# A change to a kernel

A Trainium2 kernel in raw Bass. Each change is traced through the code before it is run; then its result is given, and at the end why.

## The inputs

From the reference program:

~~~python
D_MODEL = 2048
BATCH = 1
SEQ = 256
DEPTH = 1
D_A = D_MODEL // 2
HEAD_SIZE = 64
N_HEADS_A = D_A // HEAD_SIZE
LORA_W = 64
LORA_A = 64
D_B = D_MODEL // 2
CONV_GROUPS = 16
CONV_WIDTH = 3
N_BRANCH = 2
RMS_EPS = 1e-6
GN_EPS = 64e-5
COLS_A = 3 * D_A + LORA_W + LORA_A
OFF_ZA = COLS_A
OFF_B = OFF_ZA + D_A
OFF_GATE = OFF_B + 4 * D_B
N_IN = OFF_GATE + N_BRANCH * D_MODEL
D_MIX = D_MODEL
D_HYENA = D_MIX // 2
D_ATTN = D_MIX - D_HYENA
N_DIFF_HEADS = 8
DIFF_HEAD_DIM = D_ATTN // (2 * N_DIFF_HEADS)
VAL_DIM = 2 * DIFF_HEAD_DIM
D_QK = 2 * N_DIFF_HEADS * DIFF_HEAD_DIM
D_IN = 3 * D_HYENA + 2 * D_QK + N_DIFF_HEADS * VAL_DIM
ROT_DIM = DIFF_HEAD_DIM // 4
ROPE_THETA = 500000.0
Q_BLOCK = 128
HYENA_ORDER = 2
SHORT_CONV = 3
FILTER_EMB = 33
FILTER_HIDDEN = 64
N_DIRS = 2
DECAY_TARGET = 1e-2
FAST_DECAY_PCT = 0.3
SLOW_DECAY_PCT = 1.5
MIN_DECAY = math.log(DECAY_TARGET) / SLOW_DECAY_PCT
MAX_DECAY = math.log(DECAY_TARGET) / FAST_DECAY_PCT
D_FF = 5632
LN_EPS = 1e-5
def setup_inputs(seed=0):
    out = dict(first_inputs(seed))
    for name, value in second_inputs(seed + 1).items():
        if name != "x":
            out[name + "_2"] = value
    return out
def setup_inputs(seed=0):
    import zlib
    import numpy as np
    out = dict(_drawn_inputs(seed))
    spreads = {}
    factors = {'ada_b': 3.705,
     'post_gain': 3.101,
     'w2': 3.316,
     'k_k': 8.0,
     'k_a': 3.841,
     'lnx_gain': 5.289,
     'lnx_bias': 8.0,
     'hyena_norm_g_2': 3.64,
     'lambda_q1_2': 4.078,
     'lambda_k1_2': 8.0,
     'lambda_k2_2': 8.0,
     'subln_g_2': 4.487,
     'ln2_b_2': 2.816,
     'ln3_b_2': 2.87}
    for name, (base, spread) in spreads.items():
        noise = np.random.default_rng([zlib.crc32(name.encode()), seed]).standard_normal(out[name].shape)
        drawn = base * np.exp(spread * noise) if base else spread * noise
        out[name] = __import__('jax').numpy.asarray(drawn.astype(out[name].dtype))
    for name, factor in factors.items():
        out[name] = (out[name] * factor).astype(out[name].dtype)
    return out
~~~

## The kernel

This version passes the check below. Parts that the changes do not touch are left out, as marked.

~~~python
from contextlib import ExitStack
import math
import numpy as np
import concourse.bass as bass
from concourse import mybir
F32 = mybir.dt.float32
F32R = mybir.dt.float32r
ALU = mybir.AluOpType
ACT = mybir.ActivationFunctionType
AX = mybir.AxisListType
ds = bass.ds
P = 128
T = 256
TT = T // P
D = 2048
KT = D // P
NB = 512
DA = 1024
HP = DA // P
LORA = 64
COLS_A = 3 * DA + 2 * LORA
OFF_ZA = COLS_A
OFF_B = OFF_ZA + DA
OFF_ZB = OFF_B + 3 * DA
OFF_GATE = OFF_B + 4 * DA
N_IN = OFF_GATE + 2 * D
# ... lines 27 to 29 left out
RMS_EPS = 1e-6
# ... lines 31 to 41 left out
H_LORA = 0
H_FIRST = H_LORA + 2
H_IN = H_FIRST + 16
IN_BLOCKS = (N_IN - 2 * LORA) // NB
H_PAB = H_IN + 8 * (IN_BLOCKS - 2)
# ... lines 47 to 55 left out
B_FIRST = 1
B_IN = B_FIRST + 2
B_PAB = B_IN + IN_BLOCKS - 2
B_OUT = B_PAB + 8
# ... lines 60 to 65 stand in the diff
B_FFN2 = B_OUT2 + 8
def build(nc, A, out):
    ctx = ExitStack()
    with ctx:
        def sb(name, shape, dt=F32):
            return ctx.enter_context(nc.sbuf_tensor(name, shape, dt))
        def sem(name):
            return ctx.enter_context(nc.semaphore(name))
# ... lines 74 to 81 left out
        ones = sb("ones", [P, P])
        small = sb("small", [P, 128])
        arena = sb("arena", [P, 25600])
        ps = ctx.enter_context(nc.psum_tensor("ps", [P, 8, NB], F32))
        def at(off, *dims):
            v = arena[:, off:off + math.prod(dims)]
            if len(dims) == 1:
                return v
            names = " ".join("abcd"[:len(dims)])
            return v.rearrange(f"p ({names}) -> p {names}", **dict(zip("abcd", dims)))
        def acc(block):
            b = 2 * (block % 2)
            return ps[:, b:b + 2, :]
        def tp(n):
            return ps[:, 4 + n, :]
        XRES = at(0, TT, D)
        SRC = at(4096, TT, D)
        SUM = at(8192, TT, D)
# ... lines 100 to 103 left out
        y_cat = nc.dram_tensor("y_cat", [T, D], F32).ap()
        filt = nc.dram_tensor("filt", [2, 2, P, 4 * NB], F32).ap()
        mod_gate = nc.dram_tensor("mod_gate", [1, D], F32).ap()
        hy_out = nc.dram_tensor("hy_out", [T, DA], F32).ap()
        def wait_alone(eng, semaphore, value):
            eng.wait_ge(s_ones, 1)
# ... lines 110 to 124 left out
        stg_ready = sem("stg_ready")
        stg_out = [sem(f"stg_out{n}") for n in range(2)]
        s_const = sem("s_const")
        s_rows = sem("s_rows")
# ... lines 129 to 134 stand in the diff
        mod_cols = sem("mod_cols")
        mod_row = sem("mod_row")
        mod_row_sb = sem("mod_row_sb")
        mod_stored = sem("mod_stored")
        mod_scale = sem("mod_scale")
        x_in = sem("x_in")
# ... lines 141 to 147 left out
        f_sd0 = sem("f_sd0")
# ... lines 149 to 151 left out
        f_st = sem("f_st")
        zero_rows = sem("zero_rows")
        zero_st = sem("zero_st")
        def load_chunk(sp, i, per, h, src):
            slot = h // 2 % 4
# ... lines 157 to 163 stand in the diff
            if h >= H_END:
                return
            slot = h // 2 % 4
            if h % 2 == 0:
# ... lines 168 to 170 left out
            act.activation(whi[:, h % 4, :], raw[:, slot, h % 2 * 2 * NB:(h % 2 + 1) * 2 * NB], ACT.Copy)\
               .then_inc(hi_ready, 1)
        def split_lo(dve, i, per, h):
            if h >= H_END:
                return
            dve.wait_ge(hi_ready, i * per + (h + 1))
            dve.tensor_tensor(wlo[:, h % 4, :], raw[:, h // 2 % 4, h % 2 * 2 * NB:(h % 2 + 1) * 2 * NB],
                              whi[:, h % 4, :].bitcast(F32), ALU.subtract).then_inc(lo_ready, 1)
        def products(pe, i, per, h, xh, xl, banks, first, last, cols=NB, part=None):
# ... lines 180 to 185 left out
            for k in ks:
                for t in range(TT):
                    ts = slice(t * P, (t + 1) * P)
                    dst = banks[:, t, 0:cols]
                    pe.matmul(dst, xh[:, k, ts], hi[:, k, :], start=first and k == 0, stop=False)
# ... lines 191 to 200 left out
        def transpose_group(pe, n, src, k):
            if n >= 4:
                pe.wait_ge(tp_lo, n - 3)
            for j in range(2):
                for t in range(TT):
                    mm = pe.transpose(tp(n % 4)[:, j * T + t * P:j * T + (t + 1) * P],
                                      src[:, t, (k + j) * P:(k + j + 1) * P], ident[:, :])
            mm.then_inc(tp_ready, 1)
        def take_hi(act, n, k):
            act.wait_ge(tp_ready, n + 1)
            act.activation(ahi[:, k:k + 2, :], tp(n % 4).rearrange("p (k t) -> p k t", k=2), ACT.Copy)\
# ... lines 212 to 216 left out
        G_H, G_Y, G_M, G_X1 = 0, 8, 16, 24
        G_FFN1 = 32
        G_X2 = G_FFN1 + 2 * FB
# ... lines 220 to 228 stand in the diff
        HFB = at(15360, 2, TT, NB)
        SD = at(17408, 2, TT, NB)
        KST = at(19456, 4, NB)
# ... lines 232 to 238 left out
        CACT = at(22664, 32)
        MODC = at(22696, 32)
        GROW = at(22728, 2048)
        HTMP = at(24776, 2, T)
        COEF = small[:, 0:32]
        STATS = small[:, 64:112].rearrange("p (t s v) -> p t s v", t=TT, s=4)
        MV = small[:, 112:116].rearrange("p (t v) -> p t v", t=TT)
        MSQ = small[:, 116:118]
        RSTD = small[:, 118:120]
        RTMP = small[:, 120:122]
        ada_w = A["ada_w"].rearrange("(k p) n -> p k n", p=P)
        w_in = A["w_in"].rearrange("(k p) n -> p k n", p=P)
        wk = {n: A[n].rearrange("(k p) n -> p k n", p=P) for n in
              ("p_a", "p_b", "w_out", "ffn1_w_gate_2", "ffn1_w_up_2", "ffn1_w_down_2", "w_in_2", "w_out_2",
               "ffn2_w_gate_2", "ffn2_w_up_2", "ffn2_w_down_2")}
        HY = 3 * DA
        block = ctx.enter_context(nc.Block())
        @block.sync
        def _(sp):
            sp.dma_start(ident[:, :], A["ident"]).then_inc(s_const, 16)
            sp.dma_start(ROWS[0:16, :], A["c"].rearrange("a (k p) -> (a k) p", p=P)).then_inc(s_rows, 16)
# ... lines 260 to 266 stand in the diff
                  .then_inc(ada_in[n % 4], 16)
            load_chunk(sp, 0, 0, H_LORA, w_in[:, :, 3 * DA:3 * DA + P])
            def load_block(i, per, h, w, col):
                for q in range(4):
                    load_chunk(sp, i, per, h + 2 * q, w[:, 4 * q:4 * q + 4, ds(col, NB)])
            for b in range(2):
                load_block(0, 0, H_FIRST + 8 * b, w_in, b * NB)
            with sp.Fori(0, 2) as i:
                for b in range(2):
                    load_block(i, 16, H_IN + 8 * b, w_in, i * (2 * NB) + (2 + b) * NB)
            with sp.Fori(0, 9) as i:
                for b in range(2):
                    load_block(i, 16, H_IN + 32 + 8 * b, w_in, i * (2 * NB) + (OFF_ZA + b * NB))
            with sp.Fori(0, 4) as i:
                for n, w in enumerate(("p_b", "p_a")):
                    for q in range(2):
                        load_chunk(sp, i, 8, H_PAB + 4 * n + 2 * q, wk[w][:, 4 * q:4 * q + 4, ds(i * NB, NB)])
            with sp.Fori(0, 2) as i:
                for b in range(2):
                    load_block(i, 16, H_OUT + 8 * b, wk["w_out"], i * (2 * NB) + b * NB)
            def load_ffn(h0, gate, up, down):
                load_block(0, 0, h0, wk[gate], 0)
                load_block(0, 0, h0 + 8, wk[up], 0)
                with sp.Fori(0, FB - 1) as i:
                    load_block(i, 24, h0 + 16, wk[gate], i * NB + NB)
                    load_block(i, 24, h0 + 24, wk[up], i * NB + NB)
                    for n in range(4):
                        load_chunk(sp, i, 24, h0 + 32 + 2 * n, wk[down][:, ds(i * 4, 4), n * NB:(n + 1) * NB])
                for n in range(4):
                    load_chunk(sp, 0, 0, h0 + 24 * FB - 8 + 2 * n,
                               wk[down][:, 4 * FB - 4:4 * FB, n * NB:(n + 1) * NB])
            load_ffn(H_FFN1, "ffn1_w_gate_2", "ffn1_w_up_2", "ffn1_w_down_2")
            with sp.Fori(0, 2) as i:
# ... lines 300 to 303 left out
            for part in range(2):
                with sp.Fori(0, 2) as i:
                    for b in range(2):
                        for q in range(2):
                            k = 8 * part + 4 * q
                            load_chunk(sp, i, 8, H_OUT2 + 16 * part + 4 * b + 2 * q,
                                       wk["w_out_2"][:, k:k + 4, ds(i * (2 * NB) + b * NB, NB)])
# ... lines 311 to 404 left out
        YB = at(22144, TT, DA)
        YA = at(4096, TT, DA)
# ... lines 407 to 409 left out
        GB = at(R5, 3, D)
# ... lines 411 to 413 left out
        NG = at(R5 + 4096, 2, D)
        AQ = at(8192, TT, DA)
        AK = at(10240, TT, DA)
        AV = SRC[:, :, DA:D]
# ... lines 418 to 424 left out
        HG = at(24576, DA)
# ... lines 426 to 434 left out
        AO2 = at(22528, TT, DA)
# ... lines 436 to 440 left out
        def _(pool):
            pool.memset(ones[:, :], 1.0).then_inc(s_ones, 1)
            for dst, src in ((ZT[0:33, :], A["hy_zt"]), (FW[0:33, 0, :], A["filt_w1_2"]),
                             (FW[0:64, 1, :], A["filt_w2_2"]), (FW[0:64, 2, :], A["filt_w3_2"]),
                             (FCOL[0:64, 0:4], A["filt_cols"]), (WOF[0:64, :], A["filt_w_out_2"]),
                             (FC, A["dft"][0].rearrange("(t p) f -> p t f", p=P)),
                             (FS, A["dft"][1].rearrange("(t p) f -> p t f", p=P)),
                             (BROW[0:1, :, :], A["hyena_bias_2"].rearrange("(a n) c -> a n c", a=1))):
                pool.dma_start(dst, src).then_inc(f_in, 16)
            for r in range(2):
# ... lines 451 to 456 stand in the diff
                    if u:
                        pool.wait_ge(f_sd0, u)
                    for d in range(2):
                        pool.dma_start(DEC[:, d], A["hy_decay"][d].rearrange("(t p) n -> p t n", p=P)
# ... lines 461 to 482 stand in the diff
            for a, w in enumerate((LIN[:, 0], LIN[:, 1])):
                pool.dma_start(w, tokens(proj1[2 - a:T + 2 - a, 3 * DA:3 * DA + P])).then_inc(w_lora, 16)
            pool.dma_start(MUL, A["mu_lora"].rearrange("a n -> (a n)").partition_broadcast(P)).then_inc(w_lora, 16)
            pool.dma_start(MASKS, A["masks"]).then_inc(w_kin, 16)
            def load_pair(i, p):
                for a, w in enumerate((CUR[p % 2], PRV[p % 2])):
                    for t in range(TT):
                        pool.dma_start(w[:, t], proj1[2 - a + t * P:2 - a + (t + 1) * P, 0:3 * DA]
                                       .rearrange("r (q n) -> r q n", q=3)[:, :, ds(i * (2 * P) + p * P, P)])\
                            .then_inc(w_in_s[p % 2], 16)
                pool.dma_start(PRM[p % 2], A["wkv_rows"][:, ds(i * (2 * P) + p * P, P)].partition_broadcast(P))\
                    .then_inc(w_in_s[p % 2], 16)
                pool.dma_start(WA[p % 2][0:LORA + 1], A["lora_w"].rearrange("a k n -> k a n")
                               [:, :, ds(i * (2 * P) + p * P, P)]).then_inc(w_in_s[p % 2], 16)
# ... lines 497 to 504 left out
            def load_conv(c, ns):
                def cols(back, off):
                    return tokens(proj1[2 - back:T + 2 - back, off + c * P:off + (c + 1) * P])
                for n in ns:
                    if n < 3:
                        pool.dma_start(CG[:, n], cols(n, OFF_B + DA)).then_inc(cv_in, 16)
                        pool.dma_start(HB[:, n], cols(n, OFF_B + 2 * DA)).then_inc(cv_in, 16)
                    else:
                        pool.dma_start(ZB, cols(0, OFF_ZB)).then_inc(cv_in, 16)
                        pool.dma_start(BG, cols(0, OFF_B)).then_inc(cv_in, 16)
                        pool.dma_start(CW, A["conv_w"][:, c * P:(c + 1) * P].partition_broadcast(P))\
                            .then_inc(cv_in, 16)
            def conv(c, step):
# ... lines 518 to 532 left out
                else:
# ... lines 534 to 537 left out
                    pool.dma_start(tokens(y_cat)[:, :, DA + c * P:DA + (c + 1) * P], CY).then_inc(cv_out, 16)
            def pair(i, p, c=None):
# ... lines 540 to 543 left out
                pool.dma_start(ZA, p1[:, :, ds(i * (2 * P) + (OFF_ZA + p * P), P)]).then_inc(w_za, 16)
                for lv in range(5):
# ... lines 546 to 552 left out
                    if lv == 2:
                        store_block(i, 2, 9 + 2 * p, B_IN + 6 + 2 * p,
                                    p1[:, :, ds(i * (4 * NB) + (OFF_ZA + (2 + 2 * p) * NB), NB)])
# ... lines 556 to 565 left out
                if not more:
                    pool.wait_ge(cv_out, 16 * 8)
                    pool.dma_start(YB, tokens(y_cat)[:, :, DA:D]).then_inc(yb_in, 16)
                wait_alone(pool, w_yo, i * 2 + (p + 2))
                pool.dma_start(tokens(y_cat)[:, :, ds(i * (2 * P) + p * P, P)],
                               YS.rearrange("p (t h) n -> p t (h n)", t=TT)).then_inc(w_st, 16)
                if c is not None and more:
                    load_conv(c + 2, range(4))
                store_block(i, 2, 10 + 2 * p, B_IN + 7 + 2 * p,
                            p1[:, :, ds(i * (4 * NB) + (OFF_ZA + (3 + 2 * p) * NB), NB)])
# ... lines 576 to 585 stand in the diff
            pool.wait_ge(stg_out[1], 16 * 8)
            pool.wait_ge(stg_out[0], 16 * 9)
            load_conv(0, range(4))
            for j in range(HP // 2, HP):
                pair(j // 2, j % 2, 2 * j - HP)
            pool.wait_ge(w_st, 16 * HP)
            pool.dma_start(YA, tokens(y_cat)[:, :, 0:DA]).then_inc(ya_in, 16)
            pool.wait_ge(stg_out[0], 16 * 13)
            pool.wait_ge(stg_out[1], 16 * 12)
            pool.sem_inc(m_done, 1)
            with pool.Fori(0, 4) as i:
                wait_alone(pool, m_done, i + 1)
# ... lines 598 to 604 stand in the diff
            def norm_rows(n, g, b):
                if n:
                    pool.wait_ge(x_done, 2 * n)
                for j, name in enumerate((g, b)):
                    pool.dma_start(NG[:, j], rows(A[name][0], P)).then_inc(n_bc, 16)
            pool.wait_ge(x1_done, 2)
            pool.memset(SUM, 0.0).then_inc(ff_zero, 1)
            norm_rows(0, "ln1_g_2", "ln1_b_2")
            p2 = tokens(proj2[1:T + 1, :])
            with pool.Fori(0, 2) as i:
                for b in range(2):
                    store_block(i, 1, 25 + b, B_IN2 + b, p2[:, :, ds(i * (2 * NB) + b * NB, NB)])
            def load_input(u):
                if u:
                    pool.wait_ge(hy_z, u)
                off = u % 3 * DA + u // 3 * NB
                pool.dma_start(HW, A["hyena_rows"][:, off:off + NB].partition_broadcast(P)).then_inc(hy_in, 16)
# ... lines 622 to 633 left out
            store_block(0, 0, 29, B_HY, p2[:, :, 4 * NB:5 * NB])
            pool.wait_ge(stg_out[1], 16 * (12 + 3))
            load_input(2)
            store_block(0, 0, 30, B_HY + 1, p2[:, :, 5 * NB:6 * NB])
            load_spectrum(0)
            pool.wait_ge(stg_out[0], 16 * (13 + 3))
            for n in range(4):
                pool.dma_start(TAB[:, n], A["dft"][n].rearrange("(t p) f -> p t f", p=P)).then_inc(hy_tab, 16)
            pool.dma_start(HG, rows(A["hyena_norm_g_2"][0], P)).then_inc(hy_tab, 16)
# ... lines 643 to 649 left out
            pool.dma_start(ROPE, A["rope"].rearrange("a (t p) f -> p a t f", p=P)).then_inc(at_in, 16)
            pool.dma_start(LAM, A["lambdas"].partition_broadcast(P)).then_inc(at_in, 16)
            pool.dma_start(SUBG, rows(A["subln_g_2"][0], P)).then_inc(at_in, 16)
# ... lines 653 to 655 left out
            pool.memset(SUM, 0.0).then_inc(ff_zero, 1)
# ... lines 657 to 661 left out
            for st, n in ((f_st, 64), (zero_rows, 64), (mod_stored, 16)):
                pool.wait_ge(st, n)
        @block.scalar
        def _(act):
            act.wait_ge(rows_t, 1)
            act.activation(CACT[:, 16:32], tp(0)[:, 0:16], ACT.Sigmoid).then_inc(c_sig, 1)
            for n in range(3):
                act.wait_ge(f_arg, n + 1)
                act.activation((H1, H2, H1)[n][0:64, :], KST[0:64, 0, 0:T], ACT.Sin).then_inc(f_sin, 1)
            for u in range(4):
                act.wait_ge(f_k, u + 1)
# ... lines 673 to 681 stand in the diff
                act.wait_ge(tp_ready, G_H + g + 1)
                for j in range(2):
                    k = 2 * g + j
# ... lines 685 to 687 left out
            def stage(i, per, h_end, s, blk, cols=NB):
# ... lines 689 to 691 left out
                act.activation(STG[:, s % 2, :, 0:cols], acc(blk)[:, :, 0:cols], ACT.Copy)\
# ... lines 693 to 699 left out
            for b in range(2):
                split_hi_block(0, 0, H_FIRST + 8 * b)
                stage(0, 0, H_FIRST + 8 * b + 8, 1 + b, B_FIRST + b)
            with act.Fori(0, 2) as i:
                for b in range(2):
                    split_hi_block(i, 16, H_IN + 8 * b)
                    stage(i, 16, H_IN + 8 * b + 8, 3 + b, B_IN + b)
# ... lines 707 to 712 stand in the diff
                    if b and q == 2:
                        act.wait_ge(w_lorat, 1)
                        act.activation(LORAW[0:LORA, :], tp(0)[0:LORA, 0:T], ACT.Copy).then_inc(w_loras, 1)
                        act.activation(LORAA[0:LORA, :], tp(1)[0:LORA, 0:T], ACT.Copy).then_inc(w_loras, 1)
                stage(0, 0, H_IN + 32 + 8 * b + 8, 7 + b, B_IN + 4 + b)
# ... lines 718 to 721 left out
            def pair(i, p, conv):
                h0, s0, blk = H_IN + 48 + 16 * p, 9 + 2 * p, B_IN + 6 + 2 * p
# ... lines 724 to 735 left out
                for t in range(TT):
                    act.wait_ge(w_t4p, i * 4 + (2 * p + t + 1))
                    act.activation(T4[:, t].rearrange("p a n -> p (a n)"), tp(2 + t), ACT.Copy).then_inc(w_t4, 1)
# ... lines 739 to 742 left out
                for lv in range(5):
# ... lines 744 to 746 left out
                    act.activation(UU.rearrange("p u n -> p (u n)"), tp(0), ACT.Copy).then_inc(w_ue, 1)
                    split(8 + lv)
                act.wait_ge(w_w1, i * 2 + (p + 1))
                act.activation(W1S.rearrange("p u n -> p (u n)"), tp(0)[:, 0:T], ACT.Copy)
                act.activation(AEF.rearrange("p t n -> p (t n)"), tp(1)[:, 0:T], ACT.Copy).then_inc(w_w1e, 1)
# ... lines 752 to 759 left out
                act.activation(YS.rearrange("p (t h) n -> p t h n", t=TT),
                               ps[:, 4:6, 0:P].rearrange("p h (t n) -> p t h n", t=TT), ACT.Copy)\
                   .then_inc(w_ye, 1)
                stage(i, 32, h0 + 16, s0 + 1, blk + 1)
            with act.Fori(0, HP // 4) as i:
                for p in range(2):
                    pair(i, p, False)
            with act.Fori(0, HP // 4) as i:
# ... lines 768 to 771 left out
            def gate_columns(i, first):
                for q in range(4):
                    split_hi(act, i, 8, H_PAB + q + 3)
                if first:
# ... lines 776 to 782 left out
            with act.Fori(1, 4) as i:
# ... lines 784 to 786 left out
            def sum_blocks(h, blk):
                with act.Fori(0, 2) as i:
                    for b in range(2):
                        split_hi_block(i, 16, h + 8 * b)
                        act.wait_ge(half_done, i * 16 + (h + 8 * b + 8))
                        act.activation(SUM[:, :, ds(i * (2 * NB) + b * NB, NB)], acc(blk + b), ACT.Copy)\
# ... lines 793 to 795 left out
            for t in range(TT):
                act.activation(SRC[:, t, :], SUM[:, t, :], ACT.Square, accum_out=MSQ[:, t:t + 1]).then_inc(o_sq, 1)
            for g in range(8):
                take_hi(act, G_X1 + g, 2 * g)
            def hidden_hi(i, g):
                for j in range(2):
                    act.wait_ge(tp_ready, i * 2 + (g + j + 1))
                    act.activation(ghi[:, 2 * j:2 * j + 2, :], tp(j).rearrange("p (k t) -> p k t", k=2), ACT.Copy)\
                       .then_inc(tp_hi, 1)
            def ffn(h0, blk, g0):
# ... lines 806 to 812 left out
                with act.Fori(0, FB - 1) as i:
# ... lines 814 to 820 left out
            with act.Fori(0, 2) as i:
# ... lines 822 to 827 left out
            for b in range(2, 8):
# ... lines 829 to 832 left out
                act.activation((AV, AQ, AK)[b // 2 - 1][:, :, b % 2 * NB:(b % 2 + 1) * NB], acc(B_HY + b), ACT.Copy)\
# ... lines 834 to 836 left out
            def splits(m, end):
                for h in range(m, end):
                    split_hi(act, 0, 0, H_OUT2 + h + 3)
            def upper_sum(n):
                act.wait_ge(half_done, H_OUT2 + 4 * n + 4)
                act.activation(SUM[:, :, n * NB:(n + 1) * NB], acc(B_OUT2 + n), ACT.Copy)\
# ... lines 843 to 846 left out
            for h in range(8):
                act.wait_ge(at_tp, h + 1)
                act.activation(QT[:, h, :], tp(h % 4)[:, 0:T], ACT.Copy)
                act.activation(KTT[:, h, :], tp(h % 4)[:, T:2 * T], ACT.Copy).then_inc(at_tps, 1)
# ... lines 851 to 865 left out
            for h in range(8):
                act.wait_ge(at_wt, h + 1)
                act.activation(WT2, tp(2).rearrange("p (k q) -> p k q", k=2), ACT.Copy).then_inc(at_wts, 1)
# ... lines 869 to 872 left out
                act.activation(AO[:, :, h * P:(h + 1) * P], tp(3)[:, 0:T].rearrange("p (t n) -> p t n", t=TT),
                               ACT.Copy).then_inc(at_oe, 1)
# ... lines 875 to 880 left out
            with act.Fori(0, 2) as i:
# ... lines 882 to 887 left out
        def _(pe):
# ... lines 889 to 892 left out
            pe.matmul(tp(1)[0:64, 0:T], FW[0:33, 0, :], ZT[0:33, :], start=True, stop=True).then_inc(f_mlp, 1)
            for n, src in ((1, H1), (2, H2)):
                pe.wait_ge(f_sin, n)
# ... lines 896 to 902 stand in the diff
                for d in range(2):
                    for t in range(TT):
                        col = n * 2 * DA + d * DA + cb * NB
# ... lines 906 to 911 stand in the diff
                for part, tab in enumerate((FC, FS)):
                    for m in range(2):
                        for t in range(TT):
# ... lines 915 to 931 stand in the diff
            pe.wait_ge(tp_lo, G_H + 8)
            pe.wait_ge(mod_scale, 1)
            products(pe, 0, 0, 0, ahi[:, 0:8, :], alo[:, 0:8, :], acc(B_LORA), True, False, P)
            products(pe, 0, 0, 1, ahi[:, 8:16, :], alo[:, 8:16, :], acc(B_LORA), False, True, P)
            for b in range(2):
                block_2048(pe, 0, 0, H_FIRST + 8 * b, 0, B_FIRST + b)
            with pe.Fori(0, 2) as i:
                for b in range(2):
                    block_2048(pe, i, 16, H_IN + 8 * b, 2, B_IN + b)
            for b in range(2):
                pe.wait_ge(acc_free[(B_IN + b) % 2], (B_IN + 4 + b) // 2)
# ... lines 943 to 949 stand in the diff
                            mm = pe.transpose(tp(1)[0:LORA, t * P:(t + 1) * P], LIN[:, 0, t, LORA:P], ident[:, :])
                        mm.then_inc(w_lorat, 1)
            pe.wait_ge(w_loras, 3)
            pe.wait_ge(w_kin, 16)
            with pe.Fori(0, HP // 2) as i:
                for p in range(2):
                    h0, blk, V = H_IN + 48 + 16 * p, B_IN + 6 + 2 * p, CUR[p][:, :, 2, :]
# ... lines 957 to 962 left out
                    def parts(n, end):
                        for m in range(n, end):
# ... lines 965 to 1087 left out
            with pe.Fori(1, 4) as i:
# ... lines 1089 to 1094 left out
            with pe.Fori(0, 2) as i:
# ... lines 1096 to 1101 left out
            def ffn(h0, blk, g0):
# ... lines 1103 to 1122 left out
                with pe.Fori(0, FB - 1) as i:
# ... lines 1124 to 1133 left out
            with pe.Fori(0, 2) as i:
                for b in range(2):
                    block_2048(pe, i, 16, H_IN2 + 8 * b, 2, B_IN2 + b)
            def halves(n, end):
                for m in range(n, end):
# ... lines 1139 to 1171 left out
            def upper(n, end):
                for m in range(n, end):
# ... lines 1174 to 1180 left out
            for h in range(8):
                if h >= 4:
                    pe.wait_ge(at_tps, h - 3)
                for n, src in enumerate((AQ, AK)):
                    for t in range(TT):
                        mm = pe.transpose(tp(h % 4)[:, n * T + t * P:n * T + (t + 1) * P],
                                          src[:, t, h * P:(h + 1) * P], ident[:, :])
# ... lines 1188 to 1223 left out
            with pe.Fori(0, 2) as i:
# ... lines 1225 to 1236 left out
        def _(dve):
            def bcl(ap, n):
                return ap.unsqueeze(2).to_broadcast([ap.shape[0], ap.shape[1], n])
            def rsqrt(dst, src, tmp):
                dve.tensor_scalar(tmp.bitcast(mybir.dt.int32), src.bitcast(mybir.dt.int32), 1, None,
                                  ALU.logical_shift_right)
                dve.drain()
                dve.tensor_scalar(dst.bitcast(mybir.dt.int32), tmp.bitcast(mybir.dt.int32), -1.0, 1597463007.0,
                                  ALU.mult, ALU.add)
                dve.drain()
                for _ in range(3):
                    dve.tensor_tensor(tmp, dst, dst, ALU.mult)
                    dve.drain()
                    dve.tensor_tensor(tmp, tmp, src, ALU.mult)
                    dve.drain()
                    dve.tensor_scalar(tmp, tmp, -0.5, 1.5, ALU.mult, ALU.add)
                    dve.drain()
                    dve.tensor_tensor(dst, dst, tmp, ALU.mult)
                    dve.drain()
# ... lines 1256 to 1259 left out
            dve.tensor_tensor(CACT[:, 0:16], COLS[:, 0:16], CACT[:, 16:32], ALU.mult).then_inc(c_act, 1)
            dve.drain()
            def ada(n):
                k, part = n % 16, ADA[:, n // 16 * D:(n // 16 + 1) * D]
                dve.wait_ge(ada_in[n % 4], 16 * (n // 4 + 1))
                if k == 0:
                    dve.tensor_scalar(part, raw[:, n % 4, :], CACT[:, 0:1], None, ALU.mult).then_inc(ada_done, 1)
                else:
                    dve.scalar_tensor_tensor(part, raw[:, n % 4, :], CACT[:, k:k + 1], part, ALU.mult, ALU.add)\
                       .then_inc(ada_done, 1)
# ... lines 1270 to 1285 left out
            def filter_unit(u):
                cb, n = u // 2, u % 2
                dve.wait_ge(f_h, u + 1)
                dve.wait_ge(f_dec, 32 * (cb + 1))
                dve.tensor_tensor(HFB, ps[:, 0:4, :].rearrange("p (d t) n -> p d t n", d=2), DEC, ALU.mult)\
                   .then_inc(f_sd0, 1)
                dve.drain()
                row = HFB[0:1, 0, 0, :]
                dve.tensor_tensor(row, row, BROW[0:1, n, cb * NB:(cb + 1) * NB], ALU.add)
                dve.drain()
                if u:
# ... lines 1297 to 1330 stand in the diff
                split_lo(dve, 0, 0, h)
            for g in range(8):
                dve.wait_ge(tp_hi, G_H + g + 1)
# ... lines 1334 to 1340 left out
                dve.drain()
            def split_lo_block(i, per, h):
                for q in range(8):
# ... lines 1344 to 1354 stand in the diff
            dve.tensor_tensor(LIN[:, 1], LIN[:, 1], LIN[:, 0], ALU.subtract)
            dve.memset(ST[:, 0, :], 0.0)
            dve.memset(LORAW[LORA:LORA + 1, :], 1.0)
# ... lines 1358 to 1362 left out
            for q in range(11, 21):
                split_lo(dve, 0, 0, H_IN + 32 + q)
# ... lines 1365 to 1371 left out
            def norm_keys(i, p):
# ... lines 1373 to 1381 left out
                rsqrt(WST[:, 4:8], WST[:, 0:4], small[:, 64:68])
            def pair(i, p, more):
                h0 = H_IN + 48 + 16 * p
                R, K, V = (CUR[p][:, :, n, :] for n in range(3))
                prm = PRM[p]
                def split(q):
                    split_lo(dve, i, 32, h0 + q + 2)
# ... lines 1389 to 1417 left out
                for t in range(TT):
                    dve.wait_ge(w_gram, i * 4 + (2 * p + t + 1))
                    dve.tensor_tensor(GR[:, 2 * t:2 * t + 2].rearrange("p u g n -> p u (g n)"), ps[:, 4:6, :],
                                      bc(MASKS[:, 0:4, :].rearrange("p g n -> p (g n)"), 2), ALU.mult)
                    dve.tensor_tensor(MM[:, 2 * t:2 * t + 2, :], ps[:, 6:8, t * P:(t + 1) * P], bc(MASKS[:, 4, :], 2),
# ... lines 1423 to 1438 left out
                for c in range(NCH - 1):
# ... lines 1440 to 1452 left out
                    dve.tensor_tensor(SA[rs, 2 * t:2 * t + 2, :], SA[rs, 2 * t:2 * t + 2, :], ps[rs, 4:6, 0:64],
# ... lines 1454 to 1478 left out
                rsqrt(WST[:, 16:20], WST[:, 12:16], small[:, 68:72])
# ... lines 1480 to 1495 left out
            with dve.Fori(0, HP // 2 - 1) as i:
# ... lines 1497 to 1500 left out
            def gated(i, first):
                for q in range(2 if first else 0, 4):
                    split_lo(dve, i, 8, H_PAB + q + 2)
                if first:
# ... lines 1505 to 1509 left out
                for q in range(4, 8):
                    split_lo(dve, i, 8, H_PAB + q + 2)
# ... lines 1512 to 1514 left out
                dve.tensor_tensor(SRC[:, :, ds(i * NB, NB)], MT, MU, ALU.add).then_inc(m_done, 1)
                dve.drain()
            gated(0, True)
            with dve.Fori(1, 4) as i:
# ... lines 1519 to 1521 left out
            with dve.Fori(0, 2) as i:
                for b in range(2):
                    split_lo_block(i, 16, H_OUT + 8 * b)
# ... lines 1525 to 1530 left out
            dve.tensor_scalar(MSQ, MSQ, 1.0 / D, RMS_EPS, ALU.mult, ALU.add)
            dve.drain()
            rsqrt(RSTD, MSQ, RTMP)
            for t in range(TT):
                dve.scalar_tensor_tensor(SUM[:, t, :], SUM[:, t, :], RSTD[:, t:t + 1], GB[:, 0], ALU.mult, ALU.mult)
                dve.drain()
                dve.tensor_tensor(XRES[:, t, :], XRES[:, t, :], SUM[:, t, :], ALU.add).then_inc(x1_done, 1)
# ... lines 1538 to 1611 left out
            def hyena_unit(u, m0):
# ... lines 1613 to 1629 left out
                dve.tensor_tensor(dst, ps[:, 4:6, :], HZ[:, 1 + u % 2], ALU.mult).then_inc(hy_y, 1)
# ... lines 1631 to 1766 left out
    before = same & (p[:, None] < p[None, :])
# ... lines 1768 to 1811 left out
~~~

## The check

Each version is built for the chip and then run in the instruction-level simulator with its race detector on. The run must end, and the outputs must be finite and agree with the reference within bounds. A version can fail by a data race, a semaphore race, a deadlock, NaN or inf, wrong values, a read of memory that it has not written, or a refusal by the build. The simulator fills memory that was never written with NaN and refuses most reads of bytes that still belong to an earlier tile.

## Change 1, to the kernel above

~~~diff
--- before.py
+++ after.py
@@ -60,6 +60,8 @@
 B_FFN1 = B_OUT + 4
 B_IN2 = B_FFN1 + FB * 6
 B_HY = B_IN2 + 4
+GATE_TILES = (0, 1), (2, 3), (4, 5, 6), (7, 8, 9), (10, 11, 12), (13, 14, 15)
+GATE_AFTER = (3, 7), (2, 6), (1, 4, 7), (1, 4, 7), (1, 4, 7), (1, 4, 7)
 HY_PARTS = 5, 11, 18, 32, 38, 45
 HY_UNITS = 21, 27, 48, 54
 B_OUT2 = B_IN2 + D_IN // NB
@@ -129,6 +131,8 @@
         s_ones = sem("s_ones")
         ada_in = [sem(f"ada_in{n}") for n in range(4)]
         ada_done = sem("ada_done")
+        gate_w_in = [sem(f"gate_w_in{n}") for n in range(2)]
+        gate_done = sem("gate_done")
         rows_t = sem("rows_t")
         c_sig = sem("c_sig")
         c_act = sem("c_act")
@@ -157,7 +161,7 @@
             if h >= 8:
                 sp.wait_ge(lo_ready, i * per + (h - 8 + 2))
             else:
-                sp.wait_ge(ada_done, 44 + h // 2 + 1)
+                sp.wait_ge(ada_done, 28 + h // 2 + 1)
             dst = raw[:, slot, :].rearrange("p (k n) -> p k n", n=src.shape[-1])
             sp.dma_start(dst, src).then_inc(raw_in[slot], 16)
         def split_hi(act, i, per, h):
@@ -220,9 +224,11 @@
         G_Y2 = G_X2 + 8
         G_X3 = G_Y2 + 8
         G_FFN2 = G_X3 + 8
-        ADA = at(0, 3 * D)
-        WOF = at(6144, 4 * DA)
-        DEC = at(10240, 2, TT, NB)
+        ADA = at(0, 2 * D)
+        WOF = at(4096, 4 * DA)
+        DEC = at(22728, 2, TT, NB)
+        ADAG = at(19456, D)
+        GW = [at(n * D, D) for n in range(2)]
         BROW = at(12288, 2, DA)
         FC = at(14336, TT, T)
         FS = at(14848, TT, T)
@@ -260,7 +266,7 @@
             sp.dma_start(ROWS[16:32, :], A["pre_gain"].rearrange("a (k p) -> (a k) p", p=P)).then_inc(s_rows, 16)
             sp.dma_start(ROWS[32:64, :], A["ada_b"][:, 0:2 * D].rearrange("a (k p) -> (a k) p", p=P))\
               .then_inc(s_rows, 16)
-            for n in range(48):
+            for n in range(32):
                 if n >= 4:
                     sp.wait_ge(ada_done, n - 3)
                 sp.dma_start(raw[:, n % 4, :], ada_w[:, n % 16, n // 16 * D:(n // 16 + 1) * D])\
@@ -451,6 +457,8 @@
                 pool.dma_start(proj1[r:r + 1, 0:OFF_ZB], A["zeros"][:, 0:OFF_ZB]).then_inc(zero_rows, 16)
             for r in (0, T + 1):
                 pool.dma_start(proj2[r:r + 1, 0:HY], A["zeros"][:, 0:HY]).then_inc(zero_rows, 16)
+            for t in range(TT):
+                pool.dma_start(SUM[:, t, :], A["x"][0, t * P:(t + 1) * P, :]).then_inc(x_in, 16)
             for u in range(4):
                 cb, n = u // 2, u % 2
                 if n == 0:
@@ -461,22 +469,21 @@
                                        [:, :, cb * NB:(cb + 1) * NB]).then_inc(f_dec, 16)
                 pool.wait_ge(f_ke, u + 1)
                 pool.dma_start(filt[n, cb], KST).then_inc(f_st, 16)
-            pool.wait_ge(f_sd0, 4)
-            for t in range(TT):
-                pool.dma_start(SUM[:, t, :], A["x"][0, t * P:(t + 1) * P, :]).then_inc(x_in, 16)
-            pool.wait_ge(mod_row_sb, 1)
-            pool.dma_start(mod_gate, GROW[0:1, :]).then_inc(mod_stored, 16)
             def store_block(i, per2, s, blk, dst):
                 wait_alone(pool, acc_free[blk % 2], i * per2 + (blk // 2 + 1))
                 pool.dma_start(dst, STG[:, s % 2, :, 0:dst.shape[-1]]).then_inc(stg_out[s % 2], 16)
             p1 = tokens(proj1[2:T + 2, :])
             store_block(0, 0, 0, B_LORA, p1[:, :, 3 * DA:3 * DA + P])
-            for b in range(2):
+            pool.wait_ge(f_st, 64)
+            pool.wait_ge(mod_cols, 2)
+            for b in range(6):
+                for k in GATE_TILES[b]:
+                    if k >= 2:
+                        pool.wait_ge(gate_done, k - 1)
+                    pool.dma_start(GW[k % 2], ada_w[:, k, 2 * D:3 * D]).then_inc(gate_w_in[k % 2], 16)
                 store_block(0, 0, 1 + b, B_FIRST + b, p1[:, :, b * NB:(b + 1) * NB])
-            with pool.Fori(0, 2) as i:
-                for b in range(2):
-                    store_block(i, 1, 3 + b, B_IN + b, p1[:, :, ds(i * (2 * NB) + (2 + b) * NB, NB)])
             pool.sem_inc(w_yo, 1)
+            pool.wait_ge(gate_done, 16)
             pool.wait_ge(stg_out[0], 16 * 4)
             pool.wait_ge(stg_out[1], 16 * 3)
             pool.wait_ge(zero_rows, 64)
@@ -576,10 +583,13 @@
                 wait_alone(pool, w_st, i * 32 + (16 * p + 16))
             load_pair(0, 0)
             mix_pair(0, 0)
+            pool.wait_ge(mod_row_sb, 1)
+            pool.dma_start(mod_gate, GROW[0:1, :]).then_inc(mod_stored, 16)
             for b in range(2):
                 store_block(0, 0, 7 + b, B_IN + 4 + b, p1[:, :, OFF_ZA + b * NB:OFF_ZA + (b + 1) * NB])
             pool.wait_ge(stg_out[1], 16 * 4)
             pool.wait_ge(stg_out[0], 16 * 5)
+            pool.wait_ge(mod_stored, 16)
             with pool.Fori(0, HP // 4) as i:
                 for p in range(2):
                     pair(i, p)
@@ -598,7 +608,6 @@
                 for n in range(2):
                     pool.dma_start(GA[:, n], p1[:, :, ds(i * NB + (OFF_GATE + n * D), NB)]).then_inc(ga_in, 16)
             pool.wait_ge(m_done, 5)
-            pool.wait_ge(mod_stored, 16)
             for n, src in enumerate((mod_gate[0], A["ada_b"][0, 2 * D:3 * D], A["post_gain"][0])):
                 pool.dma_start(GB[:, n], rows(src, P)).then_inc(o_bc, 16)
             pool.dma_start(XRES, tokens(A["x"][0])).then_inc(o_bc, 16)
@@ -673,9 +682,6 @@
                 if u:
                     act.wait_ge(f_st, 16 * u)
                 act.activation(KST, ps[:, 4:8, :], ACT.Copy).then_inc(f_ke, 1)
-            act.wait_ge(mod_row, 1)
-            act.activation(GROW[0:1, :].rearrange("p (a n) -> p a n", a=4), ps[0:1, 4:8, :], ACT.Copy)\
-               .then_inc(mod_row_sb, 1)
             for h in range(3):
                 split_hi(act, 0, 0, h)
             for g in range(8):
@@ -707,6 +713,10 @@
             for b in range(2):
                 for q in range(8):
                     split_hi(act, 0, 0, H_IN + 32 + 8 * b + q + 3)
+                    if b == 0 and q == 4:
+                        act.wait_ge(mod_row, 1)
+                        act.activation(GROW[0:1, :].rearrange("p (a n) -> p a n", a=4), ps[0:1, 4:8, :], ACT.Copy)\
+                           .then_inc(mod_row_sb, 1)
                     if b and q == 0:
                         act.wait_ge(w_prep, 1)
                         act.activation(LIN[:, 0, :, 0:LORA], LIN[:, 0, :, 0:LORA], ACT.Tanh).then_inc(w_prep, 1)
@@ -896,7 +906,7 @@
                 pe.matmul(tp(1)[0:64, 0:T], FW[0:64, n, :], src[0:64, :], start=True, stop=True).then_inc(f_mlp, 1)
             pe.wait_ge(f_sin, 3)
             pe.wait_ge(c_act, 1)
-            for u in range(4):
+            def filters(u):
                 cb, n = u // 2, u % 2
                 if u:
                     pe.wait_ge(f_sd0, u)
@@ -906,6 +916,19 @@
                         mm = pe.matmul(ps[:, 2 * d + t, :], H1[0:64, t * P:(t + 1) * P], WOF[0:64, col:col + NB],
                                        start=True, stop=True)
                 mm.then_inc(f_h, 1)
+            def sums(first, end):
+                pe.wait_ge(ada_done, end)
+                for j in range(first, end):
+                    mm = pe.matmul(ps[:, 0, j:j + 1], ADA[:, j * P:(j + 1) * P], ones[:, 0:1], start=True, stop=True)
+                mm.then_inc(mod_cols, 1)
+            filters(0)
+            for u in range(4):
+                if u < 3:
+                    filters(u + 1)
+                else:
+                    pe.wait_ge(s_ones, 1)
+                    pe.wait_ge(f_sd0, 4)
+                    sums(0, 16)
                 pe.wait_ge(f_sd, 2 * u + 2)
                 if u:
                     pe.wait_ge(f_ke, u)
@@ -915,17 +938,8 @@
                             mm = pe.matmul(tp(2 * part + m), tab[:, t, m * P:(m + 1) * P], SD[:, part, t, :],
                                            start=t == 0, stop=t == 1)
                 mm.then_inc(f_k, 1)
-            pe.wait_ge(ada_done, 48)
-            pe.wait_ge(s_ones, 1)
-            for j in range(32):
-                mm = pe.matmul(ps[:, 0, j:j + 1], ADA[:, j * P:(j + 1) * P], ones[:, 0:1], start=True, stop=True)
-            mm.then_inc(mod_cols, 1)
+            sums(16, 32)
             pe.wait_ge(f_ke, 4)
-            for n in range(4):
-                mm = pe.matmul(ps[0:1, 4 + n, :], ones[:, 0:1], ADA[:, 2 * D + n * NB:2 * D + (n + 1) * NB],
-                               start=True, stop=True)
-            mm.then_inc(mod_row, 1)
-            pe.wait_ge(mod_row_sb, 1)
             pe.wait_ge(x_norm, 2)
             for g in range(8):
                 transpose_group(pe, G_H + g, SRC, 2 * g)
@@ -943,7 +957,14 @@
                 for q in range(8):
                     products(pe, 0, 0, H_IN + 32 + 8 * b + q, ahi[:, 2 * q:2 * q + 2, :], alo[:, 2 * q:2 * q + 2, :],
                              acc(B_IN + b), q == 0, q == 7)
+                    if b == 0 and q == 3:
+                        pe.wait_ge(gate_done, 16)
+                        for n in range(4):
+                            mm = pe.matmul(ps[0:1, 4 + n, :], ones[:, 0:1], ADAG[:, n * NB:(n + 1) * NB],
+                                           start=True, stop=True)
+                        mm.then_inc(mod_row, 1)
                     if b and q == 1:
+                        pe.wait_ge(mod_row_sb, 1)
                         pe.wait_ge(w_prep, 2)
                         for t in range(TT):
                             pe.transpose(tp(0)[0:LORA, t * P:(t + 1) * P], LIN[:, 0, t, 0:LORA], ident[:, :])
@@ -1297,34 +1318,44 @@
                     dve.wait_ge(f_k, u)
                 dve.tensor_tensor(SD[:, 0], HFB[:, 0], HFB[:, 1], ALU.add).then_inc(f_sd, 1)
                 dve.tensor_tensor(SD[:, 1], HFB[:, 0], HFB[:, 1], ALU.subtract).then_inc(f_sd, 1)
-            for n in range(48):
+            def stats(src, t):
+                for s in range(4):
+                    dve.bn_stats(STATS[:, t, s, :], src[:, t, s * NB:(s + 1) * NB])
+                dve.drain()
+                return dve.bn_aggr(MV[:, t, :], STATS[:, t])
+            def x_statistics():
+                dve.wait_ge(x_in, 32)
+                for t in range(TT):
+                    stats(SUM, t)
+                dve.drain()
+                dve.tensor_tensor(MSQ, MV[:, :, 0], MV[:, :, 0], ALU.mult)
+                dve.drain()
+                dve.tensor_tensor(MSQ, MSQ, MV[:, :, 1], ALU.add)
+                dve.drain()
+                dve.tensor_scalar(MSQ, MSQ, RMS_EPS, None, ALU.add)
+                dve.drain()
+                rsqrt(RSTD, MSQ, RTMP)
+            def gate_tile(k):
+                dve.wait_ge(gate_w_in[k % 2], 16 * (k // 2 + 1))
+                if k == 0:
+                    dve.tensor_scalar(ADAG, GW[0], CACT[:, 0:1], None, ALU.mult).then_inc(gate_done, 1)
+                else:
+                    dve.scalar_tensor_tensor(ADAG, GW[k % 2], CACT[:, k:k + 1], ADAG, ALU.mult, ALU.add)\
+                       .then_inc(gate_done, 1)
+                dve.drain()
+            for n in range(32):
                 ada(n)
                 if n in (2, 5, 8):
                     sine_argument((n - 2) // 3)
-                if n in (12, 20, 28, 36):
-                    filter_unit((n - 12) // 8)
-            dve.wait_ge(x_in, 32)
-            def stats(src, t):
-                for s in range(4):
-                    dve.bn_stats(STATS[:, t, s, :], src[:, t, s * NB:(s + 1) * NB])
-                dve.drain()
-                return dve.bn_aggr(MV[:, t, :], STATS[:, t])
-            for t in range(TT):
-                stats(SUM, t)
-            dve.drain()
-            dve.tensor_tensor(MSQ, MV[:, :, 0], MV[:, :, 0], ALU.mult)
-            dve.drain()
-            dve.tensor_tensor(MSQ, MSQ, MV[:, :, 1], ALU.add)
-            dve.drain()
-            dve.tensor_scalar(MSQ, MSQ, RMS_EPS, None, ALU.add)
-            dve.drain()
-            rsqrt(RSTD, MSQ, RTMP)
-            dve.wait_ge(mod_cols, 1)
+                if n in (11, 15, 19, 23):
+                    filter_unit((n - 11) // 4)
+                if n == 26:
+                    x_statistics()
+            dve.wait_ge(mod_cols, 2)
             dve.tensor_tensor(MODC, ps[:, 0, 0:32], COLS[:, 32:64], ALU.add)
             dve.drain()
             dve.scalar_tensor_tensor(COEF[:, 0:16], MODC[:, 16:32], 1.0, COLS[:, 16:32], ALU.add, ALU.mult)
             dve.tensor_copy(COEF[:, 16:32], MODC[:, 0:16]).then_inc(mod_scale, 1)
-            dve.wait_ge(mod_row, 1)
             for t in range(TT):
                 dve.tensor_scalar(SRC[:, t, :], SUM[:, t, :], RSTD[:, t:t + 1], None, ALU.mult).then_inc(x_norm, 1)
             for h in range(2):
@@ -1344,11 +1375,11 @@
                     split_lo(dve, i, per, h + q + 2)
             split_lo(dve, 0, 0, 2)
             split_lo(dve, 0, 0, 3)
-            for b in range(2):
-                split_lo_block(0, 0, H_FIRST + 8 * b)
-            with dve.Fori(0, 2) as i:
-                for b in range(2):
-                    split_lo_block(i, 16, H_IN + 8 * b)
+            for b in range(6):
+                for q in range(8):
+                    split_lo(dve, 0, 0, H_FIRST + 8 * b + q + 2)
+                    if q in GATE_AFTER[b]:
+                        gate_tile(GATE_TILES[b][GATE_AFTER[b].index(q)])
             split_lo_block(0, 0, H_IN + 32)
             split_lo(dve, 0, 0, H_IN + 42)
             dve.wait_ge(w_lora, 48)
~~~

### Trace

1. The hunks in order.
 - GATE_TILES and GATE_AFTER tables are added: 16 gate tiles spread over six blocks.
 - Semaphores `gate_w_in[0..1]` and `gate_done` are added.
 - `load_chunk` for h < 8 waits `28 + h // 2 + 1` instead of 44.
 - Arena: ADA is words 0-4096, WOF 4096-8192, DEC 22728-24776, ADAG 19456-21504, GW 0-2048 and 2048-4096.
 - sync: 32 ada tiles.
 - pool: x load moved to the front; the early mod_gate store is removed; gate tile loads go between six unrolled stores; waits on `f_st`, `mod_cols` and `gate_done` are added; the mod_gate store comes after `mix_pair(0, 0)`; the `mod_stored` wait moves before the pair loop.
 - scalar: GROW copy moved to b=0, q=4 of the tail blocks.
 - PE: `filters(u+1)` pipelined, `sums` in two halves, mod_row matmuls moved to b=0, q=3.
 - vector: `ada` for 32 tiles, filter units at 11, 15, 19, 23, statistics at 26, gate tiles between splits.

2. Is raw released at the right count? Ada tile n uses slot n % 4. Chunk h=0 uses slot 0, last read by tile 28, whose increment makes `ada_done` 29; the wait is 28+0+1=29. For h=6, slot 3, tile 31, the wait is 32. This closes.

3. Filter pipeline on PE. `filters(0)` needs `f_sin` 3, met after tile 8. DVE `filter_unit(0)` after tile 11 waits `f_h` 1. PE at u=0 enters `filters(1)`, waits `f_sd0` 1, writes banks 0-3, then waits `f_sd` 2. DVE increments `f_sd0` as its PSUM read completes and then goes on to `f_sd`, so there is no cycle. At u=1, `filters(2)` waits `f_sd0` 2; unit 1 waits `f_h` 2 (already given) and `f_k` 1, given at the end of PE u=0. Unit 2 needs `f_dec` 64: pool reloads DEC after `f_ke` 2 and `f_sd0` 2. `f_ke` 2 needs `f_k` 2, which needs `f_sd` 4 from unit 1 and `f_ke` 1. Unit 2 waits for `f_k` 2 only before SD. At u=3 PE waits `f_sd0` 4 before `sums(0, 16)` writes bank 0, so DVE's last read of banks 0-3 is over. No deadlock and no bank meeting.

4. `sums`. The first half waits `ada_done` 16 and reads words 0-2048; DVE is then writing only the second part. The second half waits 32. Each matmul has start=True; the Trainium skill's PSUM page says first_mm clears bits and not data, so columns 0-15 survive. Nothing accumulates there. DVE waits `mod_cols` 2 before reading `ps[:, 0, 0:32]`. PE next writes bank 0 in the LORA product, after `mod_scale`, which DVE raises after that read.

5. Early x load. SUM is 8192-12288. WOF now ends at 8192, BROW starts at 12288, and DEC has left. No printed early user touches SUM. `x_statistics` waits `x_in` 32 and pool issues those loads without depending on DVE. Drains separate the chain and `rsqrt` ends in one; RSTD is complete before `x_norm`.

6. SRC overlaps WOF. DVE writes SRC after `mod_cols` 2. PE raises that after `filters(3)`, and PE matmuls complete in order by the skill's tensor-engine page. The removed DVE wait on `mod_row` protected ADA's old third part, which no longer lies there. This closes.

7. DEC against neighbours. CACT is 22664-22696, MODC 22696-22728, HTMP starts at 24776; DEC fills exactly 22728-24776, the GROW range. Buffers between 21504 and 22664 have left-out lines, so their ends are unseen. GROW is written only after `mod_row`, long after the fourth `f_sd0`.

8. GW over ADA, ADAG over KST. Pool waits `f_st` 64 (all four KST stores landed) and `mod_cols` 2 (all ADA reads done) before tile 0. DVE writes ADAG only after `gate_w_in[0]` 16, issued behind those waits. Tile k waits `gate_done` k-1, meaning tile k-2 was consumed, so slot k % 2 is free. Each slot has its own semaphore: tile 14 expects 16*8=128 on slot 0, tile 15 the same on slot 1. At most one load per semaphore is in flight, so the skill's warning about shared DMA semaphores does not apply. `gate_tile` drains after each accumulation.

9. Do pool, ACT and DVE block one another?
 - b=0: tiles 0 and 1 load without `gate_done`, after the B_LORA store. Tile 0 is consumed after `split_lo(H_FIRST+5)`.
 - b=1: tile 3 needs `gate_done` 2, given after `split_lo(H_FIRST+9)`. ACT splits through H_FIRST+10 before staging s=1, so this is reachable. Store s=2 follows.
 - b=2: tile 6 needs `gate_done` 5, which is tile 4 after `split_lo(H_FIRST+19)`. ACT must pass stage s=2, which needs slot 0 free from store s=0. That store is already issued.
 - b=3: tile 7 is loaded after store s=3, which needs stage s=3. DVE wants it only after `split_lo(H_FIRST+27)`, and ACT split 27 follows stage s=3. Tile 9 needs tile 7 done; ACT stage s=4 needs only store s=2.
 - b=5: tile 15 needs `gate_done` 14, which is tile 13 after `split_lo(H_FIRST+43)`; the pattern repeats. No cycle.

10. Are unrolled indices equal? blk = 1..6 replaces B_FIRST+0..1 and B_IN+0..3 with B_IN=3. Columns b*NB for b=0..5 give 3072. Slot counts: s=0,2,4,6 gives 4, and s=1,3,5 gives 3, matching the following waits. DVE runs H_FIRST+8b for six blocks, ending just before H_FIRST+48 = H_IN+32, with the same offset q+2. Two, two, three, three, three, three tiles match the GATE_AFTER lengths.

11. The mod_row matmuls. PE after q=3 (chunk H_IN+35) waits `gate_done` 16. DVE gives it after `split_lo(H_IN+33)`, independent of PE's later work; PE has already needed lo chunk 35. Banks 4-7 were last read by ACT and DVE for the x transposes; `pe.wait_ge(tp_lo, G_H + 8)` covers them. The current product uses the blk 7 accumulators, banks 2-3. ACT splits H_IN+39 first, needing chunk 35 finished, then waits `mod_row`: reachable. PE's next use of tp(0) and tp(1) is after `mod_row_sb` 1. Removing the earlier `mod_row_sb` wait leaves `f_ke` 4 guarding banks 4-7 before the x transposes. This closes.

12. What lands on ADAG or GROW before they are read? Pool waits only `gate_done` 16 before loading LIN, MUL, MASKS and pair 0, while PE still has to read 19456-21504 and ACT to write 22728-24776. If any of those buffers lies there, a race follows. Their addresses are in left-out lines, so this cannot be settled. The new `mod_stored` wait before `pair` covers later buffers over GROW, such as YB at 22144-24192.

13. The mod_gate store waits `mod_row_sb` on pool; ACT reaches that without needing stores s=7 or 8. The GB load reads mod_gate after the moved wait on `mod_stored` 16, so the DRAM order holds.

14. Weighing. Every printed count, slot and bank closes, with no cycle. The riskiest new access is PE's late read of ADAG while pair loads are running. For its producer, `pe.wait_ge(gate_done, 16)` closes it; against the pair loads only unseen addresses decide. Nothing printed shows a fault, so the forecast is a pass, with a data race in step 12 as the remaining risk.

Verdict before the run: it passes the check (chance of passing: 82 in 100).

### Result

The version passed the check.

## Why change 1 passed

A near version failed with a data race:

~~~text
RaceCondition: Single-core race (core 0)
READ(arena) without proper synchronization with prior op WRITE(arena) which is DVE instruction #133, but this READ is only synchronized with DVE instructions through #132.
Prior Instruction I-9669 : DVE TensorScalarPtr wait:S[gate_w_in0]>=16 out=[dt.float32@arena_set+19456:[[25600, 128], [1, 2048]]] in=[dt.float32@arena_set:[[25600, 128], [1, 2048]], dt.float32@arena_set+22664:[[25600, 128], [1, 1]]] op0=AluOpType.mult reverse0=False op1=AluOpType.bypass reverse1=False apply_transpose=False is_tensor_scalar_addr=False is_scalar_tensor_tensor=False is_tensor_tensor_scan=False negate_second_output=False  update:S[gate_done]++1
[cut]
~~~

From that version to this one (the hunks that bear on the fault; 5 others are left out):

~~~diff
--- before.py
+++ after.py
@@ -1334,4 +1343,5 @@
                     dve.scalar_tensor_tensor(ADAG, GW[k % 2], CACT[:, k:k + 1], ADAG, ALU.mult, ALU.add)\
                        .then_inc(gate_done, 1)
+                dve.drain()
             for n in range(32):
                 ada(n)
~~~

The easiest break was the gate accumulation on DVE. `gate_tile(0)` writes `ADAG`, and each later tile reads it back as an input of `dve.scalar_tensor_tensor(ADAG, GW[k % 2], ..., ADAG, ...)`.

No semaphore gives that order. Tile 1's load has no `gate_done` wait, because the wait applies only for `k >= 2`. From tile 2 on, `pool.wait_ge(gate_done, k - 1)` covers only tile k-2. The closing `dve.drain()` in `gate_tile` supplies the missing order.

The near version lacked that drain. Its message names the write: DVE #133, output at arena+19456, waiting `S[gate_w_in0]>=16`, updating `gate_done`. That is tile 0. The READ, ordered only through #132, is cut from the message; it is likely tile 1's read of `ADAG`. In the version that passed, four `split_lo` calls stand between tiles 0 and 1; the near version's schedule is not printed.

The rule comes from the message: a read needs synchronization with the prior write, even when the writer is on DVE. The Trainium skill agrees that DVE's automatic flush does not make a same-engine read-after-write safe. It also reports, as measured, that one intervening DVE op removed the stale read. So harm from the near version on a chip is unclear, and not run.

The `sums` and `filters` edits do not touch this pair.

The trace in hindsight. The forecast was right. Step 8 decided it with "`gate_tile` drains after each accumulation", though it gave this one clause and did not show that the semaphores leave tile k-1 uncovered. Step 14 named PE's late `ADAG` read as the riskiest access instead.

False: step 12, "Pool waits only `gate_done` 16". The code also waits `stg_out[0]` 64, `stg_out[1]` 48 and `zero_rows` 64. Its doubt survives that correction, since none of these follows PE's mod_row matmuls.

The pass settles in the simulator the address doubt of step 12 and the unseen neighbours of step 7. Steps 9 and 11 rested partly on left-out `stage`, `split_hi` and `split_hi_block` lines. The other recounts hold: splits H_FIRST+5, +9, +19, +27, +43 and H_IN+33.

To carry over. When a change adds a DVE accumulation spread between other DVE instructions, check that a drain or a semaphore orders each read of the accumulator after the previous tile's write; a buffer-release wait that trails by two tiles does not.
